# A change to a kernel

A Trainium2 kernel in raw Bass. Each change is traced through the code before it is run; then its result is given, and at the end why.

## The inputs

From the reference program:

~~~python
D_MODEL = 1024
BATCH = 1
SEQ = 256
DEPTH = 2
MEM_LEN = 256
MIX_WIDTH = D_MODEL
HG_WIDTH = MIX_WIDTH // 2
HG_HEADS = 4
HG_DK = HG_WIDTH // HG_HEADS
HG_DV = HG_WIDTH // HG_HEADS
HG_CHUNK = 64
ATT_WIDTH = MIX_WIDTH - HG_WIDTH
ATT_HEADS = 8
ATT_DH = ATT_WIDTH // ATT_HEADS
DILATED_PATTERNS = ((128, 1), (512, 4), (2048, 16))
ROPE_THETA = 10000.0
X_HEADS = 4
X_DH = D_MODEL // X_HEADS
N_GROUPS = 4
EXPERTS_PER_GROUP = 4
N_EXPERTS = N_GROUPS * EXPERTS_PER_GROUP
TOP_K_IN_GROUP = 2
EXPERT_FF = 512
NORM_EPS = 1e-6
IN_PROJ_WIDTH = 4 * HG_WIDTH + 3 * ATT_WIDTH
IN_SPLITS = (HG_WIDTH, 2 * HG_WIDTH, 3 * HG_WIDTH, 4 * HG_WIDTH,
             4 * HG_WIDTH + ATT_WIDTH, 4 * HG_WIDTH + 2 * ATT_WIDTH)
kernel_name = 'hybrid_hgrn2_dilated_attn_hmoe'
F32 = jnp.float32
_drawn_inputs = setup_inputs
def setup_inputs(seed: int = 0) -> dict:
    key = jax.random.key(seed)
    ks = jax.random.split(key, 24)
    def w(k, shape, fan_in):
        return jax.random.normal(k, shape, F32) * (fan_in ** -0.5)
    def gain(k, shape):
        return 1.0 + 0.02 * jax.random.normal(k, shape, F32)
    return {
        'x': jax.random.normal(ks[0], (BATCH, SEQ, D_MODEL), F32),
        'mem': jax.random.normal(ks[1], (BATCH, MEM_LEN, D_MODEL), F32),
        'positions': (jnp.arange(SEQ, dtype=jnp.int32)[None, :]
                      + jax.random.randint(ks[2], (BATCH, 1), 0, 4096, dtype=jnp.int32)),
        'norm_mix': gain(ks[3], (DEPTH, D_MODEL)),
        'w_in': w(ks[4], (DEPTH, D_MODEL, IN_PROJ_WIDTH), D_MODEL),
        'hg_lower_bounds': 1.0 + 0.1 * jax.random.normal(ks[5], (DEPTH, HG_WIDTH), F32),
        'hg_out_norm': gain(ks[6], (DEPTH, HG_WIDTH)),
        'w_out': w(ks[7], (DEPTH, MIX_WIDTH, D_MODEL), MIX_WIDTH),
        'norm_cross': gain(ks[8], (DEPTH, D_MODEL)),
        'norm_mem': gain(ks[9], (DEPTH, D_MODEL)),
        'wq_x': w(ks[10], (DEPTH, D_MODEL, D_MODEL), D_MODEL),
        'wkv_x': w(ks[11], (DEPTH, D_MODEL, 2 * D_MODEL), D_MODEL),
        'wo_x': w(ks[12], (DEPTH, D_MODEL, D_MODEL), D_MODEL),
        'norm_ffn': gain(ks[13], (DEPTH, D_MODEL)),
        'w_router_group': w(ks[14], (DEPTH, D_MODEL, N_GROUPS), D_MODEL),
        'w_router_expert': w(ks[15], (DEPTH, D_MODEL, N_EXPERTS), D_MODEL),
        'w_gate': w(ks[16], (DEPTH, N_EXPERTS, D_MODEL, EXPERT_FF), D_MODEL),
        'w_up': w(ks[17], (DEPTH, N_EXPERTS, D_MODEL, EXPERT_FF), D_MODEL),
        'w_down': w(ks[18], (DEPTH, N_EXPERTS, EXPERT_FF, D_MODEL), EXPERT_FF),
        'norm_final': gain(ks[19], (D_MODEL,)),
    }
def setup_inputs(seed=0):
    import zlib
    import numpy as np
    out = dict(_drawn_inputs(seed))
    spreads = {}
    factors = {'norm_cross': 4.041, 'norm_mem': 3.051, 'norm_final': 2.844}
    for name, (base, spread) in spreads.items():
        noise = np.random.default_rng([zlib.crc32(name.encode()), seed]).standard_normal(out[name].shape)
        drawn = base * np.exp(spread * noise) if base else spread * noise
        out[name] = __import__('jax').numpy.asarray(drawn.astype(out[name].dtype))
    for name, factor in factors.items():
        out[name] = (out[name] * factor).astype(out[name].dtype)
    return out
~~~

## The kernel

This version passes the check below. Parts that the changes do not touch are left out, as marked.

~~~python
import math
from contextlib import ExitStack
import numpy as np
import concourse.bass as bass
from concourse import mybir
P = 128
ALU = mybir.AluOpType
ACT = mybir.ActivationFunctionType
F32 = mybir.dt.float32
I32 = mybir.dt.int32
BF16 = mybir.dt.bfloat16
AX = mybir.AxisListType.X
D = 1024
C = D // P
T = 256
M = T // P
# ... lines 17 to 19 left out
DH = 64
# ... lines 21 to 25 left out
W = 512
# ... lines 27 to 30 left out
LATE, KEYS, WORK = SLOTS, SLOTS + 1, SLOTS + 2
LAST_SLOTS = {0: LATE, 5: KEYS, 6: WORK}
UNITS = ["k0", "k1", "v0", "v1", "hf", "hq", "hi", "av", "hg", "aq", "ak", "o0", "o1", "q0", "q1", "p0", "p1"]
# ... lines 34 to 42 stand in the diff
    jobs += [(f"{name}{k}", "A") for name in ("hf", "hq") for k in range(2)]
# ... lines 44 to 50 stand in the diff
    jobs += [(f"et{k}", "DA"[k % 2]) for k in range(6)]
    jobs += [("ap0", "D"), ("ap1", "A")]
    jobs += [(f"wo{n}{m}", "D") for m in range(M) for n in range(2)]
    jobs += [(f"t3_{m}{c}", "D") for m, c in quarters]
    jobs += [(f"qx{k}", "A") for k in range(4)]
    jobs += [(f"sx{g}{m}", "A") for g in range(2) for m in range(M)]
    jobs += [(f"pt0{jb}", "D") for jb in range(2)] + [("px0", "D"), ("px1", "A")]
    jobs += [(f"pt1{jb}", "D") for jb in range(2)] + [("px2", "D"), ("px3", "A")]
    jobs += [(f"ox{n}{m}", "D") for m in range(M) for n in range(2)]
    jobs += [(f"t5_{m}{c}", "D") for m, c in quarters]
    return jobs + [("rt", "A"), ("rl", "D"), ("rank", "D")]
JOBS = job_list()
NAMES = [n for n, _ in JOBS]
NJ = len(JOBS)
EMPTIER = dict(JOBS)
NTH = {n: sum(w == EMPTIER[n] for _, w in JOBS[:i + 1]) for i, (n, _) in enumerate(JOBS)}
EMPTIED = {w: sum(x == w for _, x in JOBS) for w in "AD"}
FIRST_ROWS = (0, 1)
OPENED_AT = {"wo00": "et0", "wo10": "et0", "wo01": "et2", "wo11": "et2", "ox00": "px2", "ox10": "ox00", "ox01": "ox00", "ox11": "ox00"}
def bank_plan(more):
    bank_of, before, free, begun = {}, {}, [(i % 8, None) for i in range(1, 9)], set()
# ... lines 72 to 74 left out
    for name in NAMES + more:
# ... lines 76 to 78 left out
        if name in more:
            free.sort(key=lambda bank: bank[0] in FIRST_ROWS)
        if name not in begun:
            begin(name)
# ... lines 83 to 89 stand in the diff
    for layer in range(DEPTH):
        units = UNITS[KV_UNITS if layer else 0:]
        at_sums = units.index("av") + 1
        order += [(layer, name, None) for name in units[:at_sums] + [SUMS] + units[at_sums:]]
# ... lines 94 to 97 left out
    for layer, key, slot in order:
# ... lines 99 to 101 left out
        places[layer, key] = slot, sum(k != SUMS for _, k in had) + 1, had[-1] if had else None
        had.append((layer, key))
    return places
PLACES = unit_places()
# ... lines 106 to 110 left out
DENSE_JOBS = 20
# ... lines 112 to 115 left out
def routed_counts():
    done = {(0, "first0"): 1, (0, "first1"): 2}
    for p in range(PAIRS):
        more = p + 1 < PAIRS
        for name in ("gate", "up", "weights", "rows0" if more else None, "act", "rows1" if more else None,
# ... lines 121 to 128 left out
    def link(self, ins):
        self.n += 1
        ins.then_inc(self.sem, 1)
        self.eng.wait_ge(self.sem, self.base + self.n)
def trunk(nc, x_in, mem_in, pos_in, inv_in, gains_in, og_in, w_mix, w_router, w_experts, nf_in, out):
    ctx = ExitStack()
    with ctx:
# ... lines 136 to 139 left out
        ring = sb("ring", [P, SLOTS, 4096])
# ... lines 141 to 145 left out
        late = sb("late", [P, 4 * M * W])
        hi = late[:, 0:M * W].rearrange("p (m n) -> p m n", m=M)
        gg = late[:, M * W:2 * M * W].rearrange("p (m n) -> p m n", m=M)
        rot = sb("rot", [P, 4 * W])
        av = late[:, 3 * M * W:].rearrange("p (m n) -> p m n", m=M)
        work = sb("work", [P, 4, HG_HEADS * T])
        S = late[:, 2 * M * W:3 * M * W].rearrange("p (m a t) -> p m a t", m=M, a=HG_HEADS)
        PT = sb("PT", [P, 3, ATT_HEADS, P])
# ... lines 154 to 170 left out
        before = sb("before", [P, P], BF16)
# ... lines 172 to 178 left out
        attT = xs[:, :, :].rearrange("p a (g t) -> p (a g) t", t=T)
# ... lines 180 to 199 left out
        loaded = [[sem(f"loaded{s}_{half}") for half in range(2)] for s in range(SLOTS + len(LAST_SLOTS))]
# ... lines 201 to 215 left out
        job_done = sem("job_done")
        empt = {"A": sem("emptied_by_scalar"), "D": sem("emptied_by_vector")}
# ... lines 218 to 221 left out
        token_sum, weight_sum = sem("token_sum"), sem("weight_sum")
# ... lines 223 to 225 left out
        rot_done = sem("rot_done")
# ... lines 227 to 262 left out
        r_loaded = [[sem(f"r_loaded{l}_{q}") for q in range(2)] for l in range(DEPTH)]
        dve_chain, pool_chain, act_chain = sem("dve_chain"), sem("pool_chain"), sem("act_chain")
        fin_done, out_done = sem("fin_done"), sem("out_done")
        def bank(name):
            return banks[BANK[name]]
        def wait_job(eng, L, name):
            eng.wait_ge(job_done, L * NJ + NAMES.index(name) + 1)
        def wait_emptied(eng, L, name):
            who = EMPTIER[name]
            eng.wait_ge(empt[who], L * EMPTIED[who] + NTH[name])
# ... lines 273 to 276 left out
        def unit(name, L=0):
            return slot_view(PLACES[L, name][0]).rearrange("p (c n) -> p c n", c=C)
        def wait_loaded(eng, L, key, half):
            slot, nth, _ = PLACES[L, key]
            eng.wait_ge(loaded[slot][half], 16 * nth)
        def wait_free(eng, L, key):
            slot, _, had = PLACES[L, key]
# ... lines 284 to 290 left out
            elif old in UNITS[:KV_UNITS]:
                eng.wait_ge(kv_done, 2 * UNITS.index(old) + 2)
            else:
                wait_job(eng, l, LAST_USE[old])
# ... lines 295 to 299 left out
        kv_unit = late[:, 0:C * W].rearrange("p (c n) -> p c n", c=C)
        tots = []
        off = 0
        for j in range(1, 7):
            tots.append(TOT[:, :, off:off + (T >> j)])
# ... lines 305 to 310 stand in the diff
            return unit(name, L)[:, 4 * k:4 * k + 4, :]
        def last(L):
            return L == DEPTH - 1
        actb_of = [(Vx[:, 0, :] if last(L) else work[:, 0, :]).rearrange("p (m n) -> p m n", m=M) for L in range(DEPTH)]
        gexp_of = [(Vx[:, 1, :] if last(L) else work[:, 2, :]).rearrange("p (m n) -> p m n", m=M) for L in range(DEPTH)]
        actT_of = [(rot[:, 0:W] if last(L) else work[:, 1, 0:W]).rearrange("p (c t) -> p c t", c=4) for L in range(DEPTH)]
# ... lines 317 to 340 left out
        rows = [rot[:, 0:D], rot[:, D:2 * D]]
        ract_of = [Vx[:, 0, 0:W] if last(L) else work[:, 0, 0:W] for L in range(DEPTH)]
        rexp_of = [Vx[:, 1, 0:W] if last(L) else work[:, 2, 0:W] for L in range(DEPTH)]
        ractT_of = [(Vx[:, 0, W:D] if last(L) else work[:, 1, 0:W]).rearrange("p (c t) -> p c t", c=4) for L in range(DEPTH)]
# ... lines 345 to 352 left out
        one1 = wsm[:, 184:216].rearrange("p (m n) -> p m n", m=M)
        def either_way(eng, L, routed, dense, routed_first=None, routed_last=None, dense_first=None, dense_last=None):
# ... lines 355 to 372 left out
        def _(sp):
            for m in range(M):
                sp.dma_start(E[:, m * D:(m + 1) * D], mem_in[m * P:(m + 1) * P, :]).then_inc(mem_loaded[m], 16)
            def load(slot, src):
                n = C * W // 2
                for half in range(2):
                    sp.dma_start(slot_view(slot)[:, half * n:(half + 1) * n], src[:, half * n:(half + 1) * n]).then_inc(loaded[slot][half], 16)
# ... lines 380 to 394 left out
        def _(pe):
            def wait_unit(L, name):
                for half in range(2):
                    wait_loaded(pe, L, name, half)
# ... lines 399 to 406 left out
            def transposes(L, name, src, rows=P):
                b = open_bank(L, name)
                for k, s in enumerate(src):
                    last = nc.tensor.transpose(b[:, k * P:(k + 1) * P], s, ident[:, :])
                close(last)
# ... lines 412 to 418 left out
            def project_T(L, name, rhs, w, n2, halves=()):
                b = open_bank(L, name)
                for k in range(2):
                    for c in range(C):
                        if halves and k == 0 and c % 4 == 0:
                            wait_emptied(pe, L, halves[c // 4])
                        last = nc.tensor.matmul(b[:, k * T:(k + 1) * T], w[:, c, (n2 + k) * P:(n2 + k + 1) * P],
                                                rhs[:, c, :], start=(c == 0), stop=(c == C - 1))
                close(last)
            def halves_of(k, steps):
                lo, hi = 2 * steps[0] - k * C, 2 * steps[-1] + 2 - k * C
                return range(max(lo, 0), max(min(hi, C), 0))
# ... lines 431 to 447 left out
            for m in range(M):
                pe.wait_ge(mem_scaled, m + 1)
                for c2 in range(2):
                    b = banks[4 + 2 * m + c2]
                    for k, s in enumerate(by_columns(memrow, m, c2)):
# ... lines 453 to 455 left out
            for L in range(DEPTH):
                if L == 0:
                    for j in range(8):
                        if j == 4:
                            pe.wait_ge(mem_kept, 4)
                        kv_job(j, banks[j], unit(UNITS[j // 2]), hT, parts=lambda half: wait_loaded(pe, L, UNITS[j // 2], half))
# ... lines 462 to 472 left out
                for name in ("hf", "hq"):
                    wait_unit(L, name)
                    for k in range(2):
                        project_T(L, f"{name}{k}", hT, unit(name, L), 2 * k, ("t1_10", "t1_11") if (name, k) == ("hf", 0) else ())
                def rows_by(name):
# ... lines 478 to 496 stand in the diff
                    close(last)
                for name, _ in FIRST_SEVENTHS:
# ... lines 499 to 505 stand in the diff
                    if j == 0:
                        pe.wait_ge(f_done, 2 * L + 2)
                        wait_emptied(pe, L, "hq1")
                    for m in range(M):
# ... lines 510 to 512 left out
                            pe.wait_ge(k_done, 14 * L + 2 * (j - 2) + m + 1)
                        b = open_bank(L, f"lev{j}_{m}")
                        for a in range(HG_HEADS):
# ... lines 516 to 527 stand in the diff
                for a in range(HG_HEADS):
                    last = nc.tensor.matmul(b[:, a * P:(a + 1) * P], K[:, a, 0:P], Q[:, a, P:T], start=True, stop=True)
                close(last)
                wait_emptied(pe, L, "lev7_1")
                wait_emptied(pe, L, "m4")
                for m in range(M):
# ... lines 534 to 536 left out
                    for a in range(HG_HEADS):
                        o = b[:, a * P:(a + 1) * P]
                        last = nc.tensor.matmul(o, S[:, m, a, :], hi[:, m, a * P:(a + 1) * P], start=True, stop=(m == 0))
                        if m:
                            last = nc.tensor.matmul(o, S01[:, a, :], hi[:, 0, a * P:(a + 1) * P], start=False, stop=True)
                    close(last)
                def scores(k):
# ... lines 544 to 546 left out
                    for i, h in enumerate(heads):
                        r = 64 * (h % 2)
                        last = nc.tensor.matmul(b[:, i * n:(i + 1) * n], attT[r:r + 64, h // 2, m * P:(m + 1) * P],
                                                attT[r:r + 64, 4 + h // 2, 0:n], start=True, stop=True)
# ... lines 551 to 562 left out
                def values(g):
                    b = open_bank(L, f"ap{g}")
                    for c in range(2):
                        for u in range(2):
                            h = 4 * g + 2 * c + u
                            nc.tensor.matmul(b[DH * u:DH * (u + 1), c * T:(c + 1) * T], av[:, 0, h * DH:(h + 1) * DH],
                                             PT0[:, h, :, :].rearrange("p m t -> p (m t)"), start=True, stop=False)
                        for u in range(2):
                            h = 4 * g + 2 * c + u
                            last = nc.tensor.matmul(b[DH * u:DH * (u + 1), c * T + P:(c + 1) * T], av[:, 1, h * DH:(h + 1) * DH],
# ... lines 573 to 580 left out
                def first_half(name, n, m):
                    if m == 0:
                        wait_unit(L, f"{name[0]}{n}")
# ... lines 584 to 590 stand in the diff
                for k in range(3, 5):
                    scores(k)
                gated_T(1)
# ... lines 594 to 600 left out
                wait_emptied(pe, L, "m3")
# ... lines 602 to 607 left out
                for i, (n, m) in enumerate(outputs):
# ... lines 609 to 792 left out
                def dense(p):
                    n4 = 4 * p + 4
                    for b2 in range(2):
                        for s in (b2, 2 + b2):
                            fill(p, s)
                            w = expert_unit(p, s).rearrange("p (c n) -> p c n", c=C)
                            for m in range(M):
                                if s < 2:
                                    pe.wait_ge(d_act[L], n4 + 2 * b2)
# ... lines 802 to 805 left out
                        for m in range(M):
                            pe.wait_ge(d_act[L], n4 + 2 * b2 + m + 1)
                            pe.wait_ge(d_actT[L], n4 + 2 * b2 + m)
# ... lines 809 to 811 left out
                            pe.wait_ge(d_actT[L], n4 + 2 * b2 + m + 1)
# ... lines 813 to 815 left out
                            for n in range(2):
                                pe.wait_ge(d_added[L], 2 * n4 + 4 * b2 + 2 * m)
# ... lines 818 to 841 left out
        def _(act):
# ... lines 843 to 851 left out
            for m in range(M):
                for c2 in range(2):
                    act.wait_ge(mem_gained, 2 * m + c2 + 1)
                    nc.scalar.activation(memT[:, 4 * c2:4 * c2 + 4, m * P:(m + 1) * P],
                                         banks[4 + 2 * m + c2][:, :].rearrange("p (c t) -> p c t", c=4), ACT.Copy).then_inc(mem_kept, 1)
# ... lines 857 to 867 left out
            def squares(count, ready=None):
                for m in range(M):
                    if ready:
                        wait_emptied(act, L, f"{ready}{m}")
                    nc.scalar.activation(sq, x[:, m, :], ACT.Square, accum_out=ss[:, m:m + 1]).then_inc(sq_done, 1)
                    act.wait_ge(sq_done, count + m + 1)
            def squares_of_sums(l):
                for m in range(M):
                    for n in range(2):
                        act.wait_ge(x_done, 4 * l + 2 * m + n + 1)
                        k = 2 * m + n
                        last = nc.scalar.activation(rot[:, k * W:(k + 1) * W], x[:, m, n * W:(n + 1) * W], ACT.Square, accum_out=ss2[:, k:k + 1])
                    last.then_inc(sq_done, 1)
                act.wait_ge(sq_done, 6 * (l + 1) + M)
            for L in range(DEPTH):
                act.wait_ge(y_done, 2 * L)
                with nc.allow_non_contiguous_dma(reason="one row to all partitions"):
                    act.dma_start(og[:, :], og_in[L:L + 1, :].rearrange("l n -> (l n)").partition_broadcast(P)).then_inc(og_loaded, 16)
                def empty(name, dst, func=ACT.Copy, scale=1.0, view=None):
                    wait_job(act, L, name)
                    src = bank(name)[:, :] if view is None else view
                    nc.scalar.activation(dst, src, func, scale=scale).then_inc(empt["A"], 1)
                def halves(name):
                    return bank(name)[:, :].rearrange("p (a t) -> p a t", a=2)
                def empty_kv(l, j, b):
# ... lines 893 to 895 left out
                    else:
                        dst, src = Vx[:, j % 2, ((j - 4) // 2) * W:((j - 4) // 2 + 1) * W], b[:, :]
                    nc.scalar.activation(dst, src, ACT.Copy).then_inc(kv_emptied, 1)
                def load_kv(u):
                    act.dma_start(late[:, 0:C * W], w_mix[L + 1, u, :, :]).then_inc(kv_loaded, 16)
# ... lines 901 to 912 left out
                for k in range(2):
                    empty(f"hf{k}", F[:, 2 * k:2 * k + 2, :], ACT.Exp, -1.0, halves(f"hf{k}"))
                for k in range(2):
                    empty(f"hq{k}", Q[:, 2 * k:2 * k + 2, :], view=halves(f"hq{k}"))
                wait_job(act, L, "m1")
                nc.scalar.activation(hi[:, 1, :], bank("m1")[:, :], ACT.Copy)
                empty("m1", hi[:, 0, :])
# ... lines 920 to 929 stand in the diff
                for m in range(M):
                    empty(f"t2_{m}", hT[:, 0:4, m * P:(m + 1) * P], view=bank(f"t2_{m}")[:, :].rearrange("p (c t) -> p c t", c=4))
                act.dma_start(og[:, 0:C * (N_GROUPS + N_EXPERTS)], w_router[L, :, :]).then_inc(router_loaded, 16)
                at = 0
                for k, (m, heads) in enumerate(SCORES):
# ... lines 935 to 941 left out
                for k in (1, 3, 5):
                    empty(f"et{k}", shares_to(k), view=bank(f"et{k}")[:, :].rearrange("p (h t) -> p h t", t=P))
                empty("ap1", hT[:, 6:8, :], view=halves("ap1"))
                if L + 1 < DEPTH:
                    load_kv(0)
                else:
                    with nc.allow_non_contiguous_dma(reason="one row to all partitions"):
# ... lines 949 to 951 left out
                for k in range(4):
                    empty(f"qx{k}", QxT[:, 2 * k:2 * k + 2, :], view=halves(f"qx{k}"))
                for g in range(2):
                    for m in range(M):
                        act.wait_ge(xmax_done, 4 * L + 2 * g + m + 1)
                        for i in range(2):
                            h = 2 * g + i
                            last = nc.scalar.activation(Px[:, m, h, :], bank(f"sx{g}{m}")[:, i * T:(i + 1) * T], ACT.Exp,
                                                        bias=xmx[:, m, h:h + 1], scale=X_DH ** -0.5, accum_out=xden[:, m, h:h + 1])
                        last.then_inc(empt["A"], 1)
                for h in (1, 3):
                    empty(f"px{h}", hT[:, 2 * h:2 * h + 2, :], view=halves(f"px{h}"))
                squares(6 * L + 4, "ox1")
                empty("rt", early[0:20, 0:T], view=bank("rt")[0:20, 0:T])
# ... lines 966 to 981 left out
                def routed(p):
                    act.wait_ge(r_jobs[L], ROUTED[p, "gate"])
                    nc.scalar.activation(rexp_of[L], banks[2][:, :], ACT.Exp, scale=-1.0).then_inc(r_gexp[L], 1)
                    act.wait_ge(r_jobs[L], ROUTED[p, "weights"])
                    nc.scalar.activation(gatedT, banks[7][:, 0:M * P].rearrange("p (m t) -> p m t", m=M), ACT.Copy).then_inc(r_evac[L], 1)
                    act.wait_ge(r_jobs[L], ROUTED[p, "act"])
                    nc.scalar.activation(ractT_of[L], banks[4][:, :].rearrange("p (c t) -> p c t", c=4), ACT.Copy).then_inc(r_evac[L], 1)
# ... lines 989 to 991 left out
                    for n in range(2):
                        act.wait_ge(r_jobs[L], ROUTED[p, f"down{n}"])
                        nc.scalar.activation(yrows[:, n * W:(n + 1) * W], banks[5 + n][:, :], ACT.Copy).then_inc(r_evac[L], 1)
                    if L + 1 < DEPTH and ROUTER_KV + p < LOOP_KV:
                        next_kv(ROUTER_KV + p, banks[0])
                def dense(p):
                    n4 = 4 * p + 4
                    for b2 in range(2):
                        for m in range(M):
                            act.wait_ge(d_jobs[L], DENSE_JOBS * p + 10 * b2 + m + 1)
                            act.wait_ge(d_act[L], n4 + 2 * b2)
                            nc.scalar.activation(gexp_of[L][:, m, :], banks[m][:, :], ACT.Exp, scale=-1.0).then_inc(d_gexp[L], 1)
# ... lines 1004 to 1013 left out
            for m in range(M):
                for n in range(2):
                    act.wait_ge(fin_done, 2 * m + n + 1)
                    act.dma_start(out[m * P:(m + 1) * P, n * W:(n + 1) * W], xs[:, m, n * W:(n + 1) * W]).then_inc(out_done, 16)
            act.wait_ge(out_done, 16 * 2 * M)
        @block.gpsimd
        def _(pool):
# ... lines 1021 to 1050 left out
            for L in range(DEPTH):
# ... lines 1052 to 1061 left out
                def weight_sums(ins):
                    ins.then_inc(weight_sum, 1)
                minus = nc.gpsimd.tensor_tensor
                b11, b21, b12, b22 = (weight_block(L, name, k) for name in ("hi", "av") for k in range(2))
                t1, t2 = weight_block(L, SUMS, 0), weight_block(L, SUMS, 1)
                for half in range(2):
                    wait_loaded(pool, L, "hi", half)
# ... lines 1069 to 1079 stand in the diff
                    pv = prev.rearrange("p a (b u) -> p a b u", u=2)
# ... lines 1081 to 1086 stand in the diff
                    for m in range(M):
                        kv = K[:, :, m * P:(m + 1) * P].rearrange("p a (b u i) -> p a b u i", u=2, i=h)[:, :, :, 0, :]
                        tv = tj[j][:, :, m * (P // h):(m + 1) * (P // h)].rearrange("p a (b u) -> p a b u", u=2)[:, :, :, 1]
                        wait_job(pool, L, f"lev{j + 1}_{m}")
# ... lines 1091 to 1099 stand in the diff
                norm(1)
                norm(2)
                pool.wait_ge(flag_done, L + 1)
# ... lines 1103 to 1115 left out
        def _(dve):
# ... lines 1117 to 1139 left out
            V.tensor_tensor(ex[0], lb[0], mx, ALU.subtract)
            V.tensor_tensor(ex[1], lb[1], mx, ALU.subtract).then_inc(lb_max, 1)
# ... lines 1142 to 1154 left out
            for table, shift in ((red, 0.25), (ang, 0.0)):
                link(V.tensor_scalar(turns, ang, 1.0 / two_pi, shift, ALU.mult, ALU.add))
                link(V.tensor_scalar(turns, turns, MAGIC, None, ALU.add))
                link(V.tensor_scalar(turns, turns, MAGIC, None, ALU.subtract))
# ... lines 1159 to 1169 left out
            ge, le, m4, m16 = (PT[:, 2, k, :] for k in range(1, 5))
# ... lines 1171 to 1185 left out
            link(V.tensor_scalar(bias10[:, :], m4, 1.0, -NEG, ALU.subtract, ALU.mult))
            link(V.scalar_tensor_tensor(bias10[:, :], m16, LN2, bias10[:, :], ALU.mult, ALU.add))
            link(V.tensor_tensor(far, lnc, bias10[:, :], ALU.subtract))
# ... lines 1189 to 1202 left out
            V.tensor_tensor(lb[0], ex[0], ex[0], ALU.subtract)
            link(V.tensor_tensor(lb[1], lb[1], ex[0], ALU.subtract))
# ... lines 1205 to 1212 left out
            for L in range(DEPTH):
                def emptied(ins):
                    ins.then_inc(empt["D"], 1)
                def rows_T(t, m, g0):
                    for c2 in range(2):
                        wait_job(dve, L, f"{t}_{m}{c2}")
                        emptied(V.tensor_tensor(hT[:, 4 * c2:4 * c2 + 4, m * P:(m + 1) * P],
                                                bank(f"{t}_{m}{c2}")[:, :].rearrange("p (c t) -> p c t", c=4),
# ... lines 1221 to 1223 left out
                for m in range(M):
                    rows_T("t1", m, 0)
                wait_emptied(dve, L, "t1_11")
                for i, (one, two, op) in enumerate(((rows_block(1, 0), rows_block(1, 1), ALU.add), (token_sums(0), rows_block(0, 0), ALU.subtract),
                                                    (rows_block(0, 0), rows_block(1, 0), ALU.subtract), (rows_block(0, 1), token_sums(1), ALU.subtract))):
                    V.tensor_tensor(token_sums(i), one, two, op).then_inc(token_sum, 1)
                    dve.wait_ge(token_sum, 4 * L + i + 1)
                def add_seventh(name, dst, src, ready):
                    wait_emptied(dve, L, ready)
                    wait_job(dve, L, name)
                    return V.tensor_tensor(dst, bank(name)[:, :], src, ALU.add)
                Fall = F[:, :, :].rearrange("p a t -> p (a t)")
                wait_emptied(dve, L, "hf1")
# ... lines 1237 to 1239 left out
                    last = V.tensor_scalar(F[:, a, :], F[:, a, :], gains[:, L, 36 + a:37 + a], gains[:, L, 32 + a:33 + a], ALU.mult, ALU.add)
                last.then_inc(f_done, 1)
                dve.wait_ge(f_done, 2 * L + 1)
# ... lines 1243 to 1258 stand in the diff
                    dve.wait_ge(gate_exp, 2 * L + m + 1)
                    g = gg[:, m, :]
                    link(V.tensor_scalar(g, g, 1.0, None, ALU.add))
                    link(V.reciprocal(g, g))
                    link(V.tensor_tensor(g, bank(f"hg{m}")[:, :], g, ALU.mult))
# ... lines 1264 to 1283 stand in the diff
                        dve.wait_ge(late_reset, L)
                    for m in range(M):
                        wait_job(dve, L, f"lev{j}_{m}")
                        emptied(V.copy_predicated(S[:, m, :, :], lev[:, j, :].bitcast(I32).unsqueeze(1).to_broadcast([P, HG_HEADS, P]),
                                                  bank(f"lev{j}_{m}")[:, :].rearrange("p (a t) -> p a t", t=P)))
# ... lines 1289 to 1291 left out
                        else:
                            h = 1 << (j - 1)
                            qv = Qm.rearrange("p a (b u i) -> p a b u i", u=2, i=h)[:, :, :, 1, :]
                            tv = tj[j - 1][:, :, m * (P // h):(m + 1) * (P // h)].rearrange("p a (b u) -> p a b u", u=2)[:, :, :, 0]
# ... lines 1296 to 1302 stand in the diff
                    dve.wait_ge(hsq_done, 2 * L + m + 1)
                    V.tensor_reduce(hss[:, m, :], rot[:, m * W:(m + 1) * W].rearrange("p (h v) -> p h v", v=P), AX, ALU.add).then_inc(hms_done, 1)
                    emptied(V.tensor_tensor(gg[:, m, :], bank(f"hp{m}")[:, :], gg[:, m, :], ALU.mult))
# ... lines 1306 to 1310 left out
                def score_part(k):
# ... lines 1312 to 1314 left out
                    at = sum(len(heads) for _, heads in SCORES[:k])
                    return eh[:, h0 // 2:h0 // 2 + nh, h0 % 2, :], at, n, nh
                def score_max(k):
                    wait_job(dve, L, f"s{k}")
                    e, at, n, nh = score_part(k)
                    src = bank(f"s{k}")[:, :].rearrange("p (g n) -> p g n", n=n)
# ... lines 1321 to 1323 left out
                    emptied(last)
# ... lines 1325 to 1339 left out
                for k in (0, 2, 4):
                    wait_job(dve, L, f"et{k}")
                    emptied(V.tensor_copy(shares_to(k), bank(f"et{k}")[:, :].rearrange("p (h t) -> p h t", t=P)))
                wait_job(dve, L, "ap0")
                emptied(V.tensor_copy(hT[:, 4:6, :], bank("ap0")[:, :].rearrange("p (a t) -> p a t", t=T)))
                def add_rows(t, k, t_next, g0):
                    for m in range(M):
                        for n in range(2):
                            wait_job(dve, L, f"{t}{n}{m}")
                            xv = x[:, m, n * W:(n + 1) * W]
                            emptied(V.tensor_tensor(xv, bank(f"{t}{n}{m}")[:, :], xv, ALU.add))
# ... lines 1351 to 1356 left out
                def memory_max(g, m):
                    wait_job(dve, L, f"sx{g}{m}")
                    mv = xmx[:, m, 2 * g:2 * g + 2]
                    link(V.tensor_reduce(mv, bank(f"sx{g}{m}")[:, :].rearrange("p (h s) -> p h s", s=T), AX, ALU.max, negate=True))
# ... lines 1361 to 1420 left out
                V.tensor_tensor(e2.unsqueeze(2), top8[:, :, 1:2], top8[:, :, 0:1], ALU.subtract).then_inc(lmax_done, 1)
# ... lines 1422 to 1488 left out
                def dense(p):
                    inner = Chain(dve, d_chain[L], DENSE_LINKS * p + 2)
                    jobs = DENSE_JOBS * p
                    for b2 in range(2):
                        for m in range(M):
# ... lines 1494 to 1498 left out
                            dve.wait_ge(d_jobs[L], jobs + 10 * b2 + 2 + m + 1)
                            V.tensor_tensor(actb_of[L][:, m, :], banks[2 + m][:, :], g, ALU.mult).then_inc(d_act[L], 1)
                        for m in range(M):
                            for n in range(2):
                                dve.wait_ge(d_jobs[L], jobs + 10 * b2 + 4 + 3 * m + 1 + n + 1)
                                xv = x[:, m, n * W:(n + 1) * W]
                                gate = gates[:, m, 2 * p + b2:2 * p + b2 + 1]
                                V.scalar_tensor_tensor(xv, banks[5 + n][:, :], gate, xv, ALU.mult, ALU.add).then_inc(d_added[L], 1)
# ... lines 1507 to 1554 left out
~~~

## The check

Each version is built for the chip and then run in the instruction-level simulator with its race detector on. The run must end, and the outputs must be finite and agree with the reference within bounds. A version can fail by a data race, a semaphore race, a deadlock, NaN or inf, wrong values, a read of memory that it has not written, or a refusal by the build. The simulator fills memory that was never written with NaN and refuses most reads of bytes that still belong to an earlier tile.

## Change 1, to the kernel above

~~~diff
--- before.py
+++ after.py
@@ -34,9 +34,10 @@
 SUMS = "sums"
 KV_UNITS = 4
 PAIRS = N_EXPERTS // 2
+TURNS = [("qT", 0), ("kT", 1), ("kT", 0), ("qT", 1)]
 FIRST_SEVENTHS = [("m1", "A"), ("m2", "D")]
-BETWEEN = [[("m6", "D"), ("m5", "D")], [("m7", "D"), ("m3", "D")], [("hg0", "D")], [("hg1", "D")],
-           [("aq0", "D")], [("aq1", "D")], [("ak0", "D")], [("ak1", "D")]]
+BETWEEN = [[("m6", "D"), ("m5", "D")], [("m7", "D"), ("m3", "D")], [("hg0", "D")], [("hg1", "D")], [("m4", "D"), ("n1", "A")],
+           [("n2", "D"), ("n6", "D")], [("n5", "D"), ("n7", "D")], [("n3", "D"), ("n4", "D")]]
 def job_list():
     quarters = [(m, c) for m in range(M) for c in range(2)]
     jobs = [(f"t1_{m}{c}", "D") for m, c in quarters]
@@ -44,7 +45,7 @@
     jobs += FIRST_SEVENTHS
     for j, some in enumerate(BETWEEN):
         jobs += some + [(f"lev{j}_{m}", "D") for m in range(M)]
-    jobs += [("m4", "D")] + [(f"{name}{m}", "A") for name in ("qT", "kT") for m in range(M)]
+    jobs += [(f"{name}{m}", "A") for name, m in TURNS]
     jobs += [("cross", "D")]
     jobs += [(f"hp{m}", "D") for m in range(M)]
     jobs += [("s0", "D"), ("s1", "D"), ("s2", "D"), ("t2_0", "A"), ("s3", "D"), ("s4", "D"), ("t2_1", "A"), ("s5", "D")]
@@ -83,7 +84,7 @@
         free.append((bank_of[name], name))
     return bank_of, before
 BANK, BANK_BEFORE = bank_plan(["router_kv0", "router_kv1"])
-LAST_USE = {"hf": "hf1", "hq": "hq1", "hi": "m4", "av": "m3", SUMS: "m5", "aq": "aq1", "ak": "ak1", "hg": "hg1",
+LAST_USE = {"hf": "hf1", "hq": "hq1", "hi": "m4", "av": "m3", SUMS: "n5", "aq": "n4", "ak": "n3", "hg": "hg1",
             "o0": "wo01", "o1": "wo11", "q0": "qx1", "q1": "qx3", "p0": "ox01", "p1": "ox11"}
 def unit_places():
     order = []
@@ -305,6 +306,8 @@
             off += T >> j
         def token_sums(i):
             return xs[:, :, :].rearrange("p m (i c t) -> p (m i) c t", c=4, t=P)[:, i, :, :]
+        def turned(w, m):
+            return rot[:, (2 * w + m) * W:(2 * w + m + 1) * W]
         def rows_block(m, k):
             return hT[:, 4 * k:4 * k + 4, m * P:(m + 1) * P]
         def weight_block(L, name, k):
@@ -478,19 +481,21 @@
                     wait_unit(L, name[:2])
                     project(L, name, hT, int(name[2]), unit(name[:2], L))
                 def seventh(name):
+                    one, two, late_sums = ("hi", "av", 4) if name[0] == "m" else ("aq", "ak", 11)
+                    t = 0 if name[0] == "m" else 4
                     rows_at, sums_at, weights, weights_at = {
-                        "m1": (rows_block(0, 0), 0, weight_block(L, "hi", 0), 0), "m2": (rows_block(0, 1), 0, weight_block(L, "hi", 1), 0),
-                        "m5": (token_sums(0), 1, weight_block(L, SUMS, 0), 1), "m6": (token_sums(1), 2, weight_block(L, SUMS, 1), 2),
-                        "m7": (token_sums(2), 3, weight_block(L, "av", 0), 3), "m3": (token_sums(3), 4, weight_block(L, "av", 1), 0),
-                        "m4": (rows_block(1, 1), 0, weight_block(L, "hi", 0), 7)}[name]
-                    if name in ("m1", "m2"):
-                        wait_loaded(pe, L, "hi", int(name[1]) - 1)
-                    if name == "m3":
-                        wait_unit(L, "av")
+                        "1": (rows_block(0, 0), 0, weight_block(L, one, 0), 0), "2": (rows_block(0, 1), 0, weight_block(L, one, 1), 0),
+                        "5": (token_sums(0), 1, weight_block(L, SUMS, 0), t + 1), "6": (token_sums(1), 2, weight_block(L, SUMS, 1), t + 2),
+                        "7": (token_sums(2), 3, weight_block(L, two, 0), t + 3), "3": (token_sums(3), 4, weight_block(L, two, 1), 0),
+                        "4": (rows_block(1, 1), 0, weight_block(L, one, 0), late_sums)}[name[1]]
+                    if name[1] in "12":
+                        wait_loaded(pe, L, one, int(name[1]) - 1)
+                    if name[1] == "3":
+                        wait_unit(L, two)
                     if sums_at:
                         pe.wait_ge(token_sum, 4 * L + sums_at)
                     if weights_at:
-                        pe.wait_ge(weight_sum, 7 * L + weights_at)
+                        pe.wait_ge(weight_sum, 11 * L + weights_at)
                     b = open_bank(L, name)
                     for c in range(4):
                         last = nc.tensor.matmul(b[:, :], rows_at[:, c, :], weights[:, c, :], start=(c == 0), stop=(c == 3))
@@ -499,7 +504,7 @@
                     seventh(name)
                 for j, some in enumerate(BETWEEN):
                     for name, _ in some:
-                        if name[0] == "m":
+                        if name[0] in "mn":
                             seventh(name)
                         else:
                             rows_by(name)
@@ -516,12 +521,10 @@
                             last = nc.tensor.matmul(b[:, a * P:(a + 1) * P], K[:, a, m * P:(m + 1) * P],
                                                     Q[:, a, m * P:(m + 1) * P], start=True, stop=True)
                         close(last)
-                seventh("m4")
-                for w, name in enumerate(("qT", "kT")):
-                    for m in range(M):
-                        pe.wait_ge(rot_done, 4 * L + 2 * w + m + 1)
-                        rr = rot[:, (2 * w + m) * W:(2 * w + m + 1) * W]
-                        transposes(L, f"{name}{m}", [rr[:, k * P:(k + 1) * P] for k in range(4)])
+                for i, (name, m) in enumerate(TURNS):
+                    pe.wait_ge(rot_done, 4 * L + i + 1)
+                    rr = turned(("qT", "kT").index(name), m)
+                    transposes(L, f"{name}{m}", [rr[:, k * P:(k + 1) * P] for k in range(4)])
                 pe.wait_ge(q_done, 16 * L + 16)
                 pe.wait_ge(k_done, 14 * L + 14)
                 b = open_bank(L, "cross")
@@ -584,7 +587,7 @@
                     held[name[1:], n, m] = open_bank(L, f"{name[1:]}{n}{m}")
                     rows_out(name, n, m, range(4))
                 outputs = [(n, m) for m in range(M) for n in range(2)]
-                wait_emptied(pe, L, "kT1")
+                wait_emptied(pe, L, "qT1")
                 for k in range(3):
                     scores(k)
                 gated_T(0)
@@ -920,10 +923,13 @@
                 for m in range(M):
                     wait_job(act, L, f"hg{m}")
                     nc.scalar.activation(gg[:, m, :], bank(f"hg{m}")[:, :], ACT.Exp, scale=-1.0).then_inc(gate_exp, 1)
-                for w, name in enumerate(("qT", "kT")):
-                    for m in range(M):
-                        empty(f"{name}{m}", attT[:, 4 * w:4 * w + 4, m * P:(m + 1) * P], scale=(DH ** -0.5 if w == 0 else 1.0),
-                              view=bank(f"{name}{m}")[:, :].rearrange("p (g t) -> p g t", t=P))
+                wait_job(act, L, "n1")
+                nc.scalar.activation(turned(0, 1), bank("n1")[:, :], ACT.Copy)
+                empty("n1", turned(0, 0))
+                for name, m in TURNS:
+                    w = ("qT", "kT").index(name)
+                    empty(f"{name}{m}", attT[:, 4 * w:4 * w + 4, m * P:(m + 1) * P], scale=(DH ** -0.5 if w == 0 else 1.0),
+                          view=bank(f"{name}{m}")[:, :].rearrange("p (g t) -> p g t", t=P))
                 for m in range(M):
                     wait_job(act, L, f"hp{m}")
                     nc.scalar.activation(rot[:, m * W:(m + 1) * W], bank(f"hp{m}")[:, :], ACT.Square).then_inc(hsq_done, 1)
@@ -1069,11 +1075,11 @@
                     wait_loaded(pool, L, "av", half)
                 wait_free(pool, L, SUMS)
                 weight_sums(minus(t1, b12, b11, ALU.subtract))
-                pool.wait_ge(weight_sum, 7 * L + 1)
+                pool.wait_ge(weight_sum, 11 * L + 1)
                 weight_sums(minus(t2, b22, t1, ALU.subtract))
-                pool.wait_ge(weight_sum, 7 * L + 2)
+                pool.wait_ge(weight_sum, 11 * L + 2)
                 weight_sums(minus(b12, b22, b12, ALU.subtract))
-                pool.wait_ge(weight_sum, 7 * L + 3)
+                pool.wait_ge(weight_sum, 11 * L + 3)
                 tot_n = 0
                 pool.wait_ge(f_done, 2 * L + 2)
                 for prev, cu in zip([F] + tots, tots):
@@ -1081,6 +1087,18 @@
                     nc.gpsimd.tensor_tensor(cu, pv[:, :, :, 0], pv[:, :, :, 1], ALU.mult).then_inc(tot_done, 1)
                     tot_n += 1
                     pool.wait_ge(tot_done, 6 * L + tot_n)
+                wait_job(pool, L, "m1")
+                weight_sums(minus(b11, b21, t2, ALU.subtract))
+                pool.wait_ge(weight_sum, 11 * L + 4)
+                c11, c21, c12, c22 = (weight_block(L, name, k) for name in ("aq", "ak") for k in range(2))
+                for half in range(2):
+                    wait_loaded(pool, L, "aq", half)
+                    wait_loaded(pool, L, "ak", half)
+                wait_job(pool, L, "m5")
+                weight_sums(minus(t1, c12, c11, ALU.subtract))
+                pool.wait_ge(weight_sum, 11 * L + 5)
+                weight_sums(minus(t2, c22, t1, ALU.subtract))
+                pool.wait_ge(weight_sum, 11 * L + 6)
                 for j in range(7):
                     h = 1 << j
                     tj = [F] + tots
@@ -1091,9 +1109,13 @@
                         nc.gpsimd.tensor_tensor(kv, kv, tv.unsqueeze(3).to_broadcast([P, HG_HEADS, P // (2 * h), h]), ALU.mult)\
                           .then_inc(k_done, 1)
                         pool.wait_ge(k_done, 14 * L + 2 * j + m + 1)
-                    if 1 <= j <= 4:
-                        wait_job(pool, L, "m1")
-                        weight_sums(minus(b11[:, j - 1, :], b21[:, j - 1, :], t2[:, j - 1, :], ALU.subtract))
+                    if j == 0:
+                        weight_sums(minus(c12, c22, c12, ALU.subtract))
+                        pool.wait_ge(weight_sum, 11 * L + 7)
+                    if j in (4, 5):
+                        wait_job(pool, L, "n1")
+                        for c in (2 * j - 8, 2 * j - 7):
+                            weight_sums(minus(c11[:, c, :], c21[:, c, :], t2[:, c, :], ALU.subtract))
                 for m in range(M):
                     pool.wait_ge(hms_done, 2 * L + m + 1)
                     root(hrs[:, m, :], hss[:, m, :], P, HG_HEADS).then_inc(hrs_done, 1)
@@ -1243,16 +1265,13 @@
                 V.tensor_scalar(K[:, :, :].rearrange("p a t -> p (a t)"), Fall, -1.0, 1.0, ALU.mult, ALU.add).then_inc(f_done, 1)
                 dve.wait_ge(og_loaded, 16 * L + 16)
                 def rotate(w, m):
-                    name = f"{('aq', 'ak')[w]}{m}"
-                    wait_job(dve, L, name)
-                    t = bank(name)[:, :].rearrange("p (h u i) -> p h u i", u=2, i=32)
-                    r = rot[:, (2 * w + m) * W:(2 * w + m + 1) * W].rearrange("p (h u i) -> p h u i", u=2, i=32)
+                    flat = turned(w, m)
+                    r = flat.rearrange("p (h u i) -> p h u i", u=2, i=32)
                     b = PT[:, 0, 0:4, :].rearrange("p a (h u i) -> p (a h) u i", u=2, i=32)
                     cs = cosT[:, m, :].unsqueeze(1).unsqueeze(1).to_broadcast([P, ATT_HEADS, 2, 32])
                     sn = sinT[:, m, :].unsqueeze(1).unsqueeze(1).to_broadcast([P, ATT_HEADS, 2, 32])
-                    V.tensor_tensor(r, t, cs, ALU.mult)
-                    emptied(V.tensor_tensor(b, t, sn, ALU.mult))
-                    wait_emptied(dve, L, name)
+                    link(V.tensor_tensor(b, r, sn, ALU.mult))
+                    link(V.tensor_tensor(r, r, cs, ALU.mult))
                     V.tensor_tensor(r[:, :, 0, :], r[:, :, 0, :], b[:, :, 1, :], ALU.subtract)
                     V.tensor_tensor(r[:, :, 1, :], r[:, :, 1, :], b[:, :, 0, :], ALU.add).then_inc(rot_done, 1)
                 def gate(m):
@@ -1264,20 +1283,39 @@
                     emptied(V.tensor_tensor(g, g, og[:, :], ALU.mult))
                 dve.wait_ge(tot_done, 6 * L + 6)
                 tj = [F] + tots
-                emptied(add_seventh("m2", hi[:, 0, :], hi[:, 0, :], "m1"))
+                def sum_seventh(name):
+                    of = name[0]
+                    one0, two0, one1, two1 = (hi[:, 0, :], av[:, 0, :], hi[:, 1, :], av[:, 1, :]) if of == "m" else \
+                        (turned(0, 0), turned(1, 0), turned(0, 1), turned(1, 1))
+                    if name[1] == "2":
+                        emptied(add_seventh(name, one0, one0, of + "1"))
+                        ready = (0, 0)
+                    elif name[1] == "6":
+                        emptied(add_seventh(name, one1, one1, of + "1"))
+                        ready = None
+                    elif name[1] == "5":
+                        emptied(add_seventh(name, two0, one1, of + "6"))
+                        ready = None
+                    elif name[1] == "7":
+                        add_seventh(name, two1, two0, of + "5")
+                        emptied(add_seventh(name, one1, one1, of + "6"))
+                        ready = (1, 1)
+                    elif name[1] == "3":
+                        emptied(add_seventh(name, two0, two0, of + "7"))
+                        ready = (1, 0)
+                    else:
+                        emptied(add_seventh(name, one1, one1, of + "7"))
+                        ready = (0, 1)
+                    if of == "n" and ready:
+                        wait_emptied(dve, L, name)
+                        rotate(*ready)
+                sum_seventh("m2")
                 for j, some in enumerate(BETWEEN):
-                    name = some[0][0]
-                    if name[:2] in ("aq", "ak"):
-                        rotate(("aq", "ak").index(name[:2]), int(name[2]))
-                    elif name[:2] == "hg":
-                        gate(int(name[2]))
-                    elif name == "m6":
-                        emptied(add_seventh("m6", hi[:, 1, :], hi[:, 1, :], "m1"))
-                        emptied(add_seventh("m5", av[:, 0, :], hi[:, 1, :], "m6"))
-                    elif name == "m7":
-                        add_seventh("m7", av[:, 1, :], av[:, 0, :], "m5")
-                        emptied(add_seventh("m7", hi[:, 1, :], hi[:, 1, :], "m6"))
-                        emptied(add_seventh("m3", av[:, 0, :], av[:, 0, :], "m7"))
+                    for name, _ in some:
+                        if name[:2] == "hg":
+                            gate(int(name[2]))
+                        elif name != "n1":
+                            sum_seventh(name)
                     if L == 0 and j == 0:
                         dve.wait_ge(rows_zeroed, 16)
                     if L and j == 0:
@@ -1296,7 +1334,6 @@
                             V.tensor_tensor(qv, qv, tv.unsqueeze(3).to_broadcast([P, HG_HEADS, P // (2 * h), h]), ALU.mult)\
                              .then_inc(q_done, 1)
                         dve.wait_ge(q_done, 16 * L + 2 * j + m + 1)
-                emptied(add_seventh("m4", hi[:, 1, :], hi[:, 1, :], "m7"))
                 wait_job(dve, L, "cross")
                 emptied(V.tensor_copy(S01[:, :, :], bank("cross")[:, :].rearrange("p (a t) -> p a t", t=P)))
                 for m in range(M):
~~~

### Trace

1. The diff, hunk by hunk.
 - `TURNS` is added. `BETWEEN` swaps `aq0/aq1/ak0/ak1` for `m4,n1 / n2,n6 / n5,n7 / n3,n4`.
 - `job_list` drops the late `m4` and orders the transposes by `TURNS`.
 - `LAST_USE`: SUMS `m5`→`n5`, `aq`→`n4`, `ak`→`n3`.
 - `turned(w, m)` names quarters of `rot`.
 - `seventh` serves both families; `weight_sum` goes from 7 to 11 per layer.
 - PE: names in `"mn"` take `seventh`; transposes follow `rot_done` 1..4; the scores wait is now `qT1`.
 - ACT: copies `n1` into `turned(0, 1)` and `turned(0, 0)`, then the `TURNS` evacuations.
 - Pool: T4 in one piece, then new `t1`, `t2`, `c12`, then four quarters of `c11`.
 - DVE: `rotate` works in place in `rot`; `sum_seventh` is added; the late `m4` add is removed.

2. Is the algebra right? Token sums are S1=A21+A22, S2=S1−A11, S3=A11−A21, S4=A12−S2. Weight sums are T1=B12−B11, T2=B22−T1, T3=B22−B12, and `b21 - t2` for the fourth.
 For n: `one0`=n1+n2. `one1`=n1+n6, later +n7+n4. `two0`=n1+n6+n5, later +n3. `two1`=`two0`+n7, taken before n3 is added. These are the four Winograd blocks. `ready` gives (0,0), (1,1), (1,0), (0,1), matching `TURNS` q0, k1, k0, q1. Values agree.

3. `weight_sum`, layer 0: 1=t1, 2=t2, 3=b12, 4=b11, 5=t1 again, 6=t2 again, 7=c12, 8–11=quarters of c11. PE waits: m5 1, m6 2, m7 3, m4 4, n5 5, n6 6, n7 7, n4 11. Layer 1 adds 11. All match, and each Pool operation before the quarters is followed by its own wait.

4. Can Pool overwrite weights still in use? `b11` is rewritten after `wait_job(pool, L, "m1")`, and m1 is its only earlier PE reader. `t1` and `t2` are rewritten after `wait_job(pool, L, "m5")`; m6 precedes m5 on PE, and matmuls complete in program order by the Trainium skill's TensorE page. T4 read the old `t2` before count 4. `c12` is read by the new t1 before count 5 and rewritten after count 6. `c11` waits for `n1`. These close.

5. Does Pool hang before its K loop? It now needs `aq` and `ak` loaded and m5 done. m5 needs only counts 1–2. lev0 and lev1 show no k_done wait that an earlier K step must meet (the index `j - 2` starts at j=2).
 If `ak` reused hi's slot, it would wait for m4, which stands behind lev3. But the old m4 stood after all levels while the old `ak0` was needed before lev6, so that placement would have hung the old code too. Reuse of av's slot needs m3, which stands before lev1 and needs no K step. n7 needs count 7, made after lev1; n4 needs 11, made after lev6, and n4 is issued after lev6. No cycle is visible.

6. DVE and ACT order: D jobs run m4, lev4, n2, n6, lev5, n5, n7, lev6, n3, n4, lev7, the same as `JOBS`, so `NTH` holds. n1 is ACT's, emptied after the hg exponentials, with both writes before the increment. DVE's n2 waits for emptied n1. In `rotate`, both products are linked, and `wait_emptied(dve, L, name)` stands before it. PE transposes wait for `rot_done` i+1. The last transpose emptied is now qT1, which the scores wait for. `attT` shares `xs` with the token sums, but PE issues the transposes after n3, so no PE read of token sums remains.

7. Bank plan: the full allocation lines are left out. The number of products is rearranged but every job has an emptier, so no missing release appears.

8. Who reads the SUMS slot last? PE's last reads are n6 (`t2`) and n5 (`t1`). Pool also reads `t2`:
 `weight_sums(minus(c11[:, c, :], c21[:, c, :], t2[:, c, :], ALU.subtract))` at j=4 and j=5. For j=4 the K step's job wait before them is `lev5_m`; for j=5 it is `lev6_m`. On PE, `BETWEEN[6]` is n5, n7 and then lev6, so the two j=5 reads of `t2` always follow the n5 job.

9. What holds the next load of that slot? `wait_free` ends with `wait_job(eng, l, LAST_USE[old])`, and for SUMS this is now `n5`. So the SP load may start once n5's job is done, before lev6, while Pool still has to read columns 2 and 3 of `t2`. Block 1 of the unit is half 1 of the slot, which SP's second `dma_start` of the load overwrites.

10. Was the same true before? Old SUMS waited for `m5`, with Pool reading `t2` through j=4. An earlier wait on SP's in-order stream could cover that: the unit taking hi's slot waits for `m4`, and the old m4 waited for `7 * L + 7`, after the last read of `t2`. Under rotating slots hi and av come before SUMS, so that wait comes first.
 Taking six slots as a trial: hi 0, av 1, SUMS 2, hg 3, aq 4, ak 5, o0 0 (m4), o1 1 (m3), q0 2 (SUMS). Seven gives o1 (m4), q0 (m3), q1 (SUMS). Eight gives q0 (m4), q1 (m3), p0 (SUMS).

11. Does m4 cover it now? `late_sums` for m is 4 and m4 sits in `BETWEEN[4]`. It proves only that the first T4 is done. The unit that would prove all quarters is the one replacing `aq`, waiting for n4 (count 11), and in rotation it is loaded after the SUMS replacement. So the chain is m4, m3, n5, then the load, with nothing from count 8–11.

12. Could something unseen cover it? Slot choice (lines 99–101), part of `wait_free` (284–290) and the SP loop (380–394) are left out. An unchanged hidden wait written for a count of 7 in layer 0 would also be short of 11. A hidden SP wait on a later event could still order it, so the finding is strong but not sealed.

13. Effect: SP's DMA write into `t2` against Pool's reads of `t2[:, 2:4, :]`, with no semaphore between them. A semaphore gates only what waits on it, and Pool and SP run independently. Wrong n4 weights could follow, but the race is met first.

14. Weighing: algebra, counts, bank release order and the rotation in place all close, and no hang is visible. The open fault is the release of SUMS at `n5`, while Pool's fourth weight sum still reads `t2` after lev6. The old protection through m4 left when m4 moved forward. The forecast is a data race between the next unit's load and the Pool read.

Verdict before the run: it fails with a data race (chance of passing: 25 in 100).

### Result

The version failed with a data race.

~~~text
RaceCondition: Single-core race (core 0)
WRITE(ring) without proper synchronization with prior op READ(ring) which is Pool instruction #49, but this WRITE is only synchronized with Pool instructions through #46. The current op is SDMA packets on HWDGE queue of SP (qSPDynamicHW) engines 0,1,2,3,4,5,6,7,8,9,10,11,12,13,14,15 (#30 on engine 0).
Prior Instruction I-7126 :  PL TensorTensor wait:S[job_done]>=26 out=[dt.float32@ring_set+16384:[[24576, 128], [1, 512]]] in=[dt.float32@ring_set+18432:[[24576, 128], [1, 512]], dt.float32@ring_set+10240:[[24576, 128], [1, 512]]] op=AluOpType.subtract  update:S[weight_sum]++1
Current Instruction I-90 :  SP DMACopy out=[dt.float32@ring_set+10240:[[24576, 128], [1, 2048]]] in=[dt.float32@in_w_mix_set+6817792:[[4096, 128], [1, 2048]]] queue=qSPDynamicHW mode=Copy oob_is_err=True cce_op=AluOpType.bypass single_packet=False ant_dge_precooked=True  update:S[loaded2_1]+=16
~~~

## Trying a fix

Steps 8 and 9 found it. SP's `I-90` overwrites `t2` at `ring_set+10240`; Pool's `I-7126` (`job_done` 26, `n1`) is already the j=4, c=0 quarter. `n5` follows lev5, which proves only `k_done` 8. `n4` waits for `weight_sum` 11, so it covers every quarter.

~~~diff
--- before.py
+++ after.py
@@ -85,5 +85,5 @@
     return bank_of, before
 BANK, BANK_BEFORE = bank_plan(["router_kv0", "router_kv1"])
-LAST_USE = {"hf": "hf1", "hq": "hq1", "hi": "m4", "av": "m3", SUMS: "n5", "aq": "n4", "ak": "n3", "hg": "hg1",
+LAST_USE = {"hf": "hf1", "hq": "hq1", "hi": "m4", "av": "m3", SUMS: "n4", "aq": "n4", "ak": "n3", "hg": "hg1",
             "o0": "wo01", "o1": "wo11", "q0": "qx1", "q1": "qx3", "p0": "ox01", "p1": "ox11"}
 def unit_places():
~~~

With `n4` as the last use, the replacement of SUMS follows `weight_sum` 11L+11 and all Pool reads of `t2`. The six-slot ring likely puts `q0` there, after `aq` and `ak` are loaded, so `n4` needs no later load and no cycle appears. Counts and bank order stay. The risks are a placement in left-out lines that makes SP wait too early, and a second race in `rot` or the banks that the first one hid; passing looks likelier. Chance of passing: 77 in 100.

The patched version passed the check.

The run confirms that releasing SUMS at `n4` orders the load after Pool's reads of `t2`, with no deadlock; the patched version was not run on a chip. It cures the fault and keeps the whole change. The load now also waits for n4's matmuls, which do not read SUMS; a direct wait for `weight_sum` 11L+11 in `wait_free` would be closer. The slot plan is in left-out lines, but the message bears out `q0`: its source offset 6817792 is 13 units of 128 × 4096 plus 2048, and `q0` is entry 13 of `UNITS`, if `w_mix` is laid out in that order.

## Why change 1 failed

The rule is the checker's: a DMA write that another engine issues must be ordered by semaphores, directly or through a chain of waits, after a compute engine's earlier reads of the same bytes.

Before the change SUMS was released at `m5`, also without regard to Pool's last reads of `t2`, but m4 waited for weight_sum 7, after all quarters, and likely held SP at the load of `o0`.

A chip is exposed too (not run): by the Trainium skill's GPSIMD Engine Reference an instruction's completion gates only what waits on its semaphore.

The trace in hindsight. The forecast was right. Steps 8, 9 and 11 decided it.

Step 9's "Pool still has to read columns 2 and 3" is too narrow, as is step 13's `t2[:, 2:4, :]`. Columns 0 and 1 are unordered as well, since lev5 needs only the j=3 products, and the message names column 0. Step 8 quoted the j=4 wait on `lev5_m` but followed only j=5.

Step 10's trial of six slots was a guess about left-out lines; the message's rows of 24576 fit six slots of 4096, with SUMS in slot 2 and aq in slot 4. Step 12's doubt about a hidden SP wait is settled: none ordered this write. Step 7 rested on left-out lines; the patched version clears it for the checker.

To carry over. When a change moves or splits the last reads of a buffer slot, check that the event releasing it follows every reader on every engine, and whether an earlier wait on the loading queue that covered them, such as m4's count, has been weakened.
